# A change to a kernel

A Trainium2 kernel in raw Bass. Each change is traced through the code before it is run; then its result is given, and at the end why.

## The inputs

From the reference program:

~~~python
D_MODEL = 2048
BATCH = 1
SEQ = 256
DEPTH = 2
DEC_BATCH = 8
DEC_SEQ = 1
PAST_LEN = 2048
PAGE_SIZE = 128
MIX_WIDTH = D_MODEL
N_MEM = 256
MEM_HEADS = 4
MEM_HEAD_DIM = 128
MEM_WIDTH = MEM_HEADS * MEM_HEAD_DIM
TOK_WIDTH = MIX_WIDTH - MEM_WIDTH
FOX_HEAD_DIM = 128
FOX_HEADS = TOK_WIDTH // FOX_HEAD_DIM
RWKV_HEAD_DIM = 64
RWKV_HEADS = TOK_WIDTH // RWKV_HEAD_DIM
DECAY_LORA = 96
ICLR_LORA = 96
SHIFT_DIM = 3 * TOK_WIDTH + DECAY_LORA + ICLR_LORA
FOX_IN = 3 * TOK_WIDTH + FOX_HEADS + MEM_WIDTH + MIX_WIDTH
RWKV_IN = SHIFT_DIM + MEM_WIDTH + MIX_WIDTH
FOX_SPLITS = (TOK_WIDTH, 2 * TOK_WIDTH, 3 * TOK_WIDTH, 3 * TOK_WIDTH + FOX_HEADS, 3 * TOK_WIDTH + FOX_HEADS + MEM_WIDTH)
RWKV_SPLITS = (SHIFT_DIM, SHIFT_DIM + MEM_WIDTH)
SHIFT_SPLITS = (TOK_WIDTH, 2 * TOK_WIDTH, 3 * TOK_WIDTH, 3 * TOK_WIDTH + DECAY_LORA)
N_FOX_LAYERS = (DEPTH + 1) // 2
N_RWKV_LAYERS = DEPTH // 2
Q_BLOCK = 128
RMS_EPS = 1e-6
GN_EPS = 64e-5
NEG_INF = -1e30
~~~

The reference program's inputs, by name, type and shape:

~~~text
x_prompt: float32 [1, 256, 2048]
x_sample: float32 [8, 1, 2048]
cache_fox_k: float32 [1, 160, 128, 12, 128]
cache_fox_v: float32 [1, 160, 128, 12, 128]
cache_fox_logf: float32 [1, 160, 128, 12]
cache_mem_k: float32 [2, 8, 256, 4, 128]
cache_mem_v: float32 [2, 8, 256, 4, 128]
state_rwkv_wkv: float32 [1, 8, 24, 64, 64]
state_rwkv_shift: float32 [1, 8, 1, 4800]
page_table: int32 [8, 16]
mem_prompt: float32 [1, 256, 2048]
g_pre: float32 [2, 2048]
g_post: float32 [2, 2048]
g_mem: float32 [2, 2048]
w_mem: float32 [2, 2048, 1024]
w_o: float32 [2, 2048, 2048]
fox_w_in: float32 [1, 2048, 7180]
fox_b_f: float32 [1, 12]
rwkv_w_in: float32 [1, 2048, 7360]
rwkv_mu: float32 [1, 4800]
rwkv_w0: float32 [1, 1536]
rwkv_w_w2: float32 [1, 96, 1536]
rwkv_a0: float32 [1, 1536]
rwkv_w_a2: float32 [1, 96, 1536]
rwkv_k_k: float32 [1, 1536]
rwkv_k_a: float32 [1, 1536]
rwkv_r_k: float32 [1, 1536]
rwkv_ln_w: float32 [1, 1536]
rwkv_ln_b: float32 [1, 1536]
~~~

## The kernel

This version passes the check below. Parts that the changes do not touch are left out, as marked.

~~~python
from contextlib import ExitStack
import numpy as np
import concourse.bass as bass
from concourse import mybir
F32 = mybir.dt.float32
I32 = mybir.dt.int32
ALU = mybir.AluOpType
ACT = mybir.ActivationFunctionType
AX = mybir.AxisListType
P = 128
D = 2048
KT = D // P
NPR = 256
NS = 8
T = NPR + NS
# ... lines 16 to 21 left out
RP = 12
LORA = 96
SHT = 38
U = 256
RW = 3 * P
RUNIT = KT * RW
# ... lines 28 to 30 left out
VUNIT = OFF_SH + 3 * NS
KRING = 4
VRING = 4
AR = 11930
# ... lines 35 to 38 left out
BLK = 16
MU_R, MU_K, MU_V, W0, A0, K_K, K_A, R_K = range(8)
C_ID, C_ONE, C_BO, C_TRI, C_CAUS = 0, 128, 384, 512, 640
C_I64 = 768
C_REV = C_I64 + 64
C_N = C_REV + 128
# ... lines 45 to 70 left out
UNITS = [("wq", n, "q", 2 * n) for n in range(6)] + [("wqm0", n, "qm", 2 * n) for n in range(2)]
# ... lines 72 to 78 left out
    for name, unit, kind in (("wkv", 2 * n, "k"), ("wkv", 2 * n + 1, "v")):
# ... lines 80 to 104 left out
M_LORA, M_QM1, M_RKV, M_G1, M_WO1 = 88, 90, 94, 130, 146
# ... lines 106 to 108 left out
TH = T // 2
# ... lines 110 to 121 left out
KST = [sum(NPG[:n]) for n in range(N_STREAMS + 1)]
NK = KST[-1]
# ... lines 124 to 128 left out
    turn, at = divmod(v - V_WIDE, KRING + VRING)
# ... lines 130 to 161 left out
G1_UNITS = (0, 1, 2, 4, 3, 5, 6, 7)
G1_TILES = [2 * v + t for v in G1_UNITS for t in range(2)]
G1_KEPT = 6
EARLY_AT = {(RP - 2 + n // 12, n % 12): [n] for n in range(25)}
# ... lines 166 to 171 stand in the diff
LAST_FILL = NK + 8
def steps_of_slots():
    weight = [0.6 if n < FIRST else 0.7 if n < VSLOT[0] else 1.0 if n < NK - NS else 0.55 for n in range(LAST_FILL)]
    ends = [sum(weight[:n + 1]) / sum(weight) for n in range(LAST_FILL)]
    out, spent = [[] for _ in range(SLOTS)], 0.0
    for x in STEPS0:
        for part in [(*x, n) for n in range(4)] if x[0] == "unit" else [x]:
            out[min(sum(e <= spent / TOTAL0 + 1e-9 for e in ends), SLOTS - 1)].append(part)
# ... lines 180 to 189 left out
def trunk_step(nc, I, O):
    ctx = ExitStack()
    with ctx:
        def sb(name, shape, dt=F32):
            return ctx.enter_context(nc.sbuf_tensor(name, shape, dt))
        sems = {}
        def sem(name):
            if name not in sems:
                sems[name] = ctx.enter_context(nc.semaphore(name))
            return sems[name]
        xT = sb("xT", [P, KT, T])
        qT = xT
        hT = sb("hT", [P, KT, T])
# ... lines 203 to 205 left out
        kvr = sb("kvr", [P, 2 * (RUNIT + VUNIT)])
        cst = sb("cst", [P, C_N])
# ... lines 208 to 217 left out
        arena = sb("arena", [P, AR])
        class Region:
            def __init__(self, ap, size):
                self.ap, self.size, self.at = ap, size, 0
            def take(self, *shape, parts=P):
                n = int(np.prod(shape))
                a = self.ap[0:parts, self.at:self.at + n]
                self.at += n
                assert self.at <= self.size, (self.at, self.size)
                if len(shape) == 1:
                    return a
                names = "abcd"[:len(shape)]
                return a.rearrange(f"p ({' '.join(names)}) -> p {' '.join(names)}",
                                   **{x: s for x, s in zip(names, shape)})
        psum = ctx.enter_context(nc.psum_tensor("psum", [P, 8, 512], F32))
        A, B, Wp, Y = (psum[:, n, :] for n in (2, 3, 4, 7))
# ... lines 234 to 240 left out
        ident = cst[:, C_ID:C_ID + P]
        ones = cst[:, C_ONE:C_ONE + P]
# ... lines 243 to 253 left out
        S = r0.take(2, PAGES * FH)
# ... lines 255 to 295 left out
        def unit_full(u):
            if u in (2, 3):
                return sem(f"g_full{u - 2}"), 16
# ... lines 299 to 305 left out
        r1 = Region(arena, AR)
# ... lines 307 to 313 left out
        late2_at = r1.at
# ... lines 315 to 328 left out
        CT = r1.take(P)
        Cn = r1.take(P)
        SA = r1.take(P)
        ST = r1.take(P)
        S0p = r1.take(P)
        sc4 = r1.take(2, 4)
        hs4 = r1.take(4)
        ys = r1.take(2, NS)
        rh = r1.take(NS, 2)
        Wq = r1.take(4, 64)
# ... lines 339 to 344 stand in the diff
        Pp1 = rg.take(2, NPR)
        PT1 = rg.take(2, NPR)
        rg1 = Region(gflat, KT * T)
        NM = rg1.take(2, 4, P)
        TU = vmr[:, :, :, :].rearrange("p a b c -> p (a b c)").rearrange("p (q n) -> p q n", q=4)
        bk = Region(kmT[:, :, :].rearrange("p h t -> p (h t)"), MH * NMEM)
        Nb, Ub, Tb = (bk.take(BLK, BLK, parts=32) for _ in range(3))
        tb = bk.take(64, parts=32)
# ... lines 353 to 370 left out
        SM1 = rl2.take(2, 32)
        PM1 = rl2.take(96)
        mx1, dg1, ps1 = (rl2.take(32) for _ in range(3))
        rden1, o11 = (rl2.take(NS, MH) for _ in range(2))
        m121 = rl2.take(1)
        gunit = kvr[:, 0:3 * KT * U].rearrange("p (r n) -> p r n", r=3)
        wsum = wring[:, :, :].rearrange("p a (s k n) -> p a s k n", s=4, k=KT // 2)
        tsum = hT[:, :, :].rearrange("p k t -> p (k t)").rearrange("p (s k t) -> p s k t", s=4, k=KT // 2)
        u1, u2, u3, u4 = (arena[:, n * TH:(n + 1) * TH] for n in range(4))
        RESIDUAL = [(0, 1), (1, 2), (2, 4), (4, 6), (6, 8), (8, 12), (12, 14), (14, 16)]
        SUMS_LEFT = 5
        ADDED = [(0, 2, True), (2, 4, True), (4, 7, True), (7, 10, False), (10, 13, False), (13, 15, False), (15, 16, False)]
        ADD_BANKS = (0, 1, 3, 4, 5, 6, 7)
        def few_slot(i):
# ... lines 385 to 391 stand in the diff
                late_full(v + 8)
        def few_weights(i):
            w = gunit[:, few_slot(i), :].rearrange("p (k n) -> p k n", k=KT)
            lo, hi = w[:, 0:KT // 2, :], w[:, KT // 2:KT, :]
            return lo[:, :, 0:P], hi[:, :, 0:P], lo[:, :, P:U], hi[:, :, P:U]
        def few_inputs():
            lo, hi = gT[:, 0:KT // 2, :], gT[:, KT // 2:KT, :]
            return lo[:, :, 0:TH], lo[:, :, TH:T], hi[:, :, 0:TH], hi[:, :, TH:T]
        def few_bank(i, q):
            return psum[:, 2 + 3 * ((i + 1) % 2) + q // 3, q % 3 * TH:(q % 3 + 1) * TH]
        LATE = {n + EARLY: [("q", n + 1)] for n in range(1, NS - 1)}
        LATE[EARLY] = [("q", 0), ("q", 1)]
        LATE.update({22: [("max", 0)], 23: [("spread", 0)], 24: [("values", 0)], 25: [("den", 0)], 26: [("out", 0)],
                     27: [("values", 1)], 29: [("out", 1)]})
        def gate_at(n):
            return sg[:, n, :] if n < G1_KEPT else gT[:, n, :]
# ... lines 408 to 418 left out
        class Chain:
            def __init__(self, eng, name):
                self.eng, self.s, self.n, self.i, self.per = eng, sem(name), 0, None, 0
            def do(self, ins):
                self.n += 1
                ins.then_inc(self.s, 1)
                self.eng.wait_ge(self.s, val(self.i, self.per, self.n))
            def enter(self, i, per):
                self.i, self.per, self.n0 = i, per, self.n
            def leave(self, count):
                assert self.n - self.n0 == self.per, f"{self.n - self.n0} steps an iteration, not {self.per}"
                self.n, self.i = self.n0 + count * self.per, None
        FS = 128 + 16 + 32 + 32
        near = nc.dram_tensor("near", (4, 8, BLK * BLK), F32, kind="Internal").ap()
# ... lines 433 to 438 stand in the diff
            sp.dma_start(gvec[:, :, :, :].rearrange("p a l k -> p (a l k)"), I["gvec"]).then_inc(sem("vec_in"), 16)
            for c in range(4):
                sp.dma_start(xT[:, 4 * c:4 * c + 4, :], I["xT"][:, 4 * c:4 * c + 4, :]).then_inc(sem(f"x_quarter{c}"), 16)
                part = slice(4 * c * U, (4 * c + 4) * U)
                sp.dma_start(wring[:, 0, part], I["wq"][0][:, part]).then_inc(sem(f"proj_in{c}"), 16)
            sp.dma_start(cst[:, :], I["consts"]).then_inc(sem("const_in"), 16)
            def unit(arr, index, slot, full=None):
                dst = wring[:, slot, :]
                if isinstance(index, int):
                    src = arr[index]
                else:
                    src = arr[bass.ds(index, 1)].rearrange("a p n -> (a p) n")
                sp.dma_start(dst[:, 0:src.shape[1]], src).then_inc(sem(full or f"proj_in{2 + slot}"), 16)
            for u, (name, index, kind, first) in enumerate(UNITS):
                if kind == "wo" and index >= PLAIN0:
                    sp.wait_ge(sem("v_used"), NK)
                    if index >= PLAIN0 + 3:
                        sp.wait_ge(sem("p_done"), M_WO0 + 2 * (index - 3) + 2)
                    slot = (index - PLAIN0) % 3
                    sp.dma_start(gunit[:, slot, :], I[name][index]).then_inc(sem(f"g_full{slot}"), 16)
                    continue
                if u in (2, 3):
                    sp.dma_start(unit_at(u), I[name][index]).then_inc(unit_full(u)[0], 16)
                    continue
                if u >= 4:
                    sp.wait_ge(sem("p_done"), 2 * u - 2 if u >= 6 else 2 * u - 6)
                if u:
                    unit(I[name], index, u % 2, f"w0_full{u % 2}")
                if u == 5:
                    sp.wait_ge(sem("p_done"), 8)
                    sp.dma_start(gflat[:, 0:KT * NMEM], I["memT"].rearrange("p k t -> p (k t)")).then_inc(sem("mem_in"), 16)
                if u == 1:
                    sp.dma_start(bf[:, :], I["bf"]).then_inc(sem("vec_in2"), 16)
                    sp.dma_start(muL[:, :], I["muL"]).then_inc(sem("vec_in2"), 16)
                    sp.dma_start(lnv[:, :, :].rearrange("p a b -> p (a b)"), I["lnv"]).then_inc(sem("vec_in2"), 16)
                    sp.dma_start(shL[:, :, :], I["shL"]).then_inc(sem("vec_in2"), 16)
                if (kind, first) == ("wo", 0):
# ... lines 476 to 479 left out
                    sp.dma_start(xT[:, :, :], I["xT"]).then_inc(sem("x_in2"), 16)
            sp.wait_ge(sem("p_done"), M_LORA - 2)
            for n in range(2):
                sp.dma_start(wring[:, 0, n * KT * LORA:(n + 1) * KT * LORA], I["wl"][n]).then_inc(sem("proj_in2"), 16)
            sp.wait_ge(sem("p_done"), M_LORA)
            unit(I["wqm1"], 0, 1)
            def pair(index, name, dst, full):
                src = I[name][index] if isinstance(index, int) else I[name][bass.ds(index, 1)].rearrange("a p n -> (a p) n")
                sp.dma_start(dst, src).then_inc(sem(full), 16)
# ... lines 489 to 491 left out
            sp.wait_ge(sem("p_done"), M_LORA + 2)
# ... lines 493 to 496 left out
            sp.wait_ge(sem("p_done"), M_QM1 + 4)
            sp.dma_start(masks, I["masks"]).then_inc(sem("masks_in"), 16)
            def blocks(n):
# ... lines 500 to 505 left out
                sp.wait_ge(sem("fs_out"), n + 1)
                sp.dma_start(solvedU.rearrange("q b n -> (q b) n"), Ub.rearrange("p s t -> p (s t)")).then_inc(sem("fs"), 16)
                sp.dma_start(solvedT.rearrange("q b n -> (q b) n"), Tb.rearrange("p s t -> p (s t)")).then_inc(sem("fs"), 16)
# ... lines 509 to 516 stand in the diff
                    sp.wait_ge(sem("prepared"), o + 1)
                    pair(o + 2, "vrkv", vunit[:, o % 2, :], f"v1_full{o % 2}")
                    sp.wait_ge(sem(f"pair_stored{o % 2}"), 16 * (o // 2 + 1))
                    pair(o + 2, "s0", s0[:, o % 2, :], f"s0_full{o % 2}")
                if o == RP - 3:
                    late_unit(0)
                if o == RP - 2:
                    late_unit(1)
                    late_unit(2)
                if o + 3 < RP:
                    sp.wait_ge(sem("p_done"), M_RKV + 3 * (o + 2))
# ... lines 528 to 546 left out
        def _(pool):
            pool.dma_start(pts[:, :], I["pt"].rearrange("(a b) -> a b", a=1)).then_inc(sem("pt_in"), 16)
            pool.dma_start(ptc[:, :], I["pt"].rearrange("(a b) -> a b", b=1)).then_inc(sem("pt_in"), 16)
# ... lines 550 to 553 left out
            def page(name, ring, full, n, stream, j):
                if stream == MS:
                    pool.dma_start(ring[:, n % KRING, 0:1024].rearrange("p (t n) -> p t n", t=2),
                                   I["cm" + name][j].rearrange("(t p) n -> p t n", p=P)).then_inc(sem(f"{full}{n % KRING}"), 16)
# ... lines 558 to 561 left out
            pool.wait_ge(sem("p_done"), 2)
            for slot in range(SLOTS):
# ... lines 564 to 568 left out
                if slot in V_EARLY:
                    n = V_EARLY[slot]
                    if n == 0:
                        pool.wait_ge(sem("p_done"), 6)
# ... lines 573 to 575 left out
                if slot in V_AT and V_AT[slot] >= VRING:
                    n = V_AT[slot]
                    i = STREAM_OF[n]
                    in_keys, _ = value_place(n)
                    if in_keys and n < V_WIDE + KRING:
                        pool.wait_ge(sem("k_used"), NK - V_WIDE - KRING + n + 1)
# ... lines 582 to 587 stand in the diff
                    if name == "cmv":
                        pool.wait_ge(sem("k_used"), NK + j + 1)
                    pool.dma_start(kpg[:, j, :].rearrange("p (t n) -> p t n", t=2), I[name][NS + j].rearrange("(t p) n -> p t n", p=P))\
                        .then_inc(sem(f"{full}{j % 4}"), 16)
        @block.tensor
        def _(pe):
            mm = nc.tensor.matmul
            def tile(m, rhs, n):
# ... lines 596 to 600 left out
                if bank < 2:
                    pe.wait_ge(sem("p_free"), m + 1)
                for k in range(KT):
                    last = mm(psum[:, bank, 0:n], w[:, k, t * P:(t + 1) * P], rhs[:, k, 0:n], start=(k == 0), stop=(k == KT - 1))
                last.then_inc(sem("p_done"), 1)
            def half_tile(m, half, rhs, n):
                u, t = m // 2, m % 2
                if half == 0:
                    if t == 0:
                        pe.wait_ge(*unit_full(u))
                    pe.wait_ge(sem("p_free"), m + 1)
# ... lines 612 to 614 left out
                if half:
                    last.then_inc(sem("p_done"), 1)
            def first_tiles():
                for c in range(4):
                    pe.wait_ge(sem(f"proj_in{c}"), 16)
                    pe.wait_ge(sem("h_out"), c + 1)
                    for t in range(2):
# ... lines 622 to 624 left out
                        if c == 3:
                            last.then_inc(sem("p_done"), 1)
            def lora_tiles():
                pe.wait_ge(sem("proj_in2"), 48)
                pe.wait_ge(sem("y_out"), 2 * FEW0)
                for k in range(KT):
                    pe.wait_ge(sem("h_out"), 8 + k + 1)
                    for t in range(2):
                        w = wring[:, 0, t * KT * LORA:(t + 1) * KT * LORA].rearrange("p (k n) -> p k n", k=KT)
                        last = mm(psum[0:LORA, 6 + t, 0:T], w[:, k, :], hT[:, k, :], start=(k == 0), stop=(k == KT - 1))
                        if k == KT - 1:
                            last.then_inc(sem("p_done"), 1)
# ... lines 637 to 646 left out
                    pe.wait_ge(sem("p_free"), m + 1 if t >= 2 else M_LORA + 2)
# ... lines 648 to 651 left out
                    last.then_inc(sem("p_done"), 1)
# ... lines 653 to 658 left out
                    pe.wait_ge(sem("p_free"), m + 1)
# ... lines 660 to 664 left out
                    last.then_inc(sem("p_done"), 1)
            def few_products(i):
# ... lines 667 to 670 left out
                t1, t2, t3, t4 = (tsum[:, n, :, :] for n in range(4))
# ... lines 672 to 695 left out
                product(Q3, s4, b22).then_inc(sem("p_done"), 2)
# ... lines 697 to 760 left out
                pe.wait_ge(sem("p_free"), M_OF[f"m{layer}", MH + h] + 1 + 2)
# ... lines 762 to 766 left out
                pe.wait_ge(sem("p_free"), M_OF["v", 2 * n + 1] + 1 + 2)
# ... lines 768 to 779 left out
            def step(name, *at):
                if name == "unit":
                    _, _, kind, first = UNITS[at[0]]
# ... lines 783 to 807 left out
                            pe.wait_ge(sem("p_free"), M_OF["m0", 3] + 1 + 2)
# ... lines 809 to 811 left out
                        pe.wait_ge(sem("p_free"), M_OF["k", h // 2 * 2 + 1] + 1 + 2)
                        scores(at[0], kvp[:, h % 2, 0:NPR], qT[:, h, 0:NPR], True)
                elif name == "T":
                    pe.wait_ge(sem(B_FREE["T", at[0]][0]), B_FREE["T", at[0]][1])
# ... lines 816 to 838 left out
                    pe.wait_ge(sem("p_free"), M_OF["q", 3] + 1 + 2)
                if n == 2 and c:
                    pe.wait_ge(sem("p_free"), M_OF["q", 4 * c + 3] + 1 + 2)
                if x == MS and c == 0:
                    pe.wait_ge(sem("p_free"), M_OF["qm", 3] + 1 + 2)
# ... lines 844 to 847 left out
            def largest(n):
# ... lines 849 to 853 left out
                nc.tensor.transpose(A[0:nh, 0:P], mx[:, 0:nh], ident).then_inc(sem("sm_mt"), 1)
            def spread_largest(n):
                nh = 32 if STREAMS[n] == MS else FH
                pe.wait_ge(sem("sm_dg"), n + 1)
                mm(A[:, 256:256 + nh], cst[0:nh, C_ONE:C_ONE + P], dg[0:nh, 0:nh], start=True, stop=True).then_inc(sem("sm_mb"), 1)
            def denominators(n):
                nh = 32 if STREAMS[n] == MS else FH
                pe.wait_ge(sem("sm_ps"), n + 1)
                mm(A[:, 256:256 + nh], ones, ps[:, 0:nh], start=True, stop=True).then_inc(sem("sm_den"), 1)
            def page_values(v):
# ... lines 864 to 886 left out
                last.then_inc(sem("v_used"), 1)
# ... lines 888 to 893 left out
            def late_step(name, n):
                if name == "q":
                    nth = CST[-1] + n
                    if n == 0:
                        pe.wait_ge(sem("pair_done"), RP)
                    pe.wait_ge(sem("qb_c"), nth)
                    for h in range(MH):
                        q = qT1[:, h, NPR + n:NPR + n + 1]
                        last = nc.tensor.transpose(Wp[:, h * P:(h + 1) * P], q.to_broadcast([P, P]), ident)
# ... lines 903 to 915 stand in the diff
                        pe.wait_ge(sem("ov_c"), OV_COPIES + 2)
                    for j in range(4 * n, 4 * n + 4):
                        pe.wait_ge(sem(f"v_full{j % 4}"), 16 * (V_FILLS + 4))
                        for t in range(2):
                            for h in range(MH):
                                last = mm(Vp[32 * h:32 * h + 32, (j % 4) * P:(j % 4 + 1) * P], PM1[:, t * 32 + 4 * j:t * 32 + 4 * j + 32],
                                          kpg[:, j, t * 512 + h * P:t * 512 + (h + 1) * P],
                                          start=(t == 0), stop=(t == 1), skip_group_check=True)
                    last.then_inc(sem("v_used"), 1)
                else:
                    pe.wait_ge(sem("ov_c"), OV_COPIES + 2 * n + 1)
                    for b in range(4):
                        last = nc.tensor.transpose(Vp[:, b * P:(b + 1) * P], ov1[:, b * P:(b + 1) * P], ident)
                    last.then_inc(sem("ov_t"), 1)
# ... lines 930 to 942 left out
            for u in range(QROWS):
                if u == 0:
# ... lines 945 to 947 left out
                    mm(A[:, 0:T], ones, oT[:, 4, 0:T], start=True, stop=True).then_inc(sem("n_ss"), 1)
# ... lines 949 to 991 left out
            def turn_of(o):
# ... lines 993 to 1004 left out
                        pe.wait_ge(sem("p_free"), m + 1)
# ... lines 1006 to 1011 left out
                        last.then_inc(sem("p_done"), 1)
# ... lines 1013 to 1147 left out
                if not prepare and fill:
                    heads = {0: "S0", 2: "T0 S1", 3: "O0", 4: "T1 S2", 5: "O1", 6: "T2 S3", 7: "O2", 8: "T3", 9: "O3"}
                    for n in range(12):
                        project_part(n)
                        for x in heads.get(n, "").split():
                            h = int(x[1])
                            nth = MH + FH + h
                            if x == "S0":
                                pe.wait_ge(sem("p_free"), M_QM1 + 4 + 2)
# ... lines 1157 to 1199 left out
                solved(1)
                project_part(11)
                outputs(1)
# ... lines 1203 to 1213 stand in the diff
            mm(A[:, 0:T], ones, acc1, start=True, stop=False)
            for n in range(2):
                pe.wait_ge(sem("n_sq"), 4 + n + 1)
                last = mm(A[:, 0:T], ones, sq1[:, n, :], start=False, stop=n == 1)
            last.then_inc(sem("n_ss"), 1)
            pe.wait_ge(sem("y_out"), 2 * (FEW0 + 8))
            for n, bank in enumerate(ADD_BANKS):
                mm(psum[:, bank, 0:T], ident, xT[:, n, :], start=True, stop=False)
            for n, bank in enumerate(ADD_BANKS):
                chunk = [k0 <= n < k1 for k0, k1, _ in ADDED].index(True)
                pe.wait_ge(sem("y_normed"), chunk + 1)
                mm(psum[:, bank, 0:T], ident, oT[:, n, :], start=False, stop=True).then_inc(sem("p_done"), 1)
        @block.scalar
        def _(act):
            ac = nc.scalar.activation
            act.dma_start(wfb, I["wf"]).then_inc(sem("wf_in"), 16)
            act.sem_inc(sem("p_free"), 2)
            def tile_out(i, per, m, dst, n, func=ACT.Copy, scale=1.0, width=P, then=None):
                act.wait_ge(sem("p_done"), val(i, per, m + 1))
                ac(dst, psum[0:width, m % 2, 0:n], func, scale=scale).then_inc(sem("p_free"), 1)
# ... lines 1234 to 1238 left out
            def output_tile(layer, j):
                sq, nth, n = (sq0, sq1)[layer], 16 * layer + j, TILES[layer][j]
                if layer == 0 and j < 2 * PLAIN0:
                    m = M_WO0 + j
                    act.wait_ge(sem("p_done"), m + 1)
# ... lines 1244 to 1246 left out
                    ac(sq[:, j % 2, :], psum[:, m % 2, 0:T], ACT.Square).then_inc(sem("p_free"), 1)
# ... lines 1248 to 1254 left out
                ac(oT[:, n, :], oT[:, n, :], ACT.Copy, scale=gpost(layer)[:, n:n + 1]).then_inc(sem("p_free"), 1)
            def memory_tile(layer, m, n):
# ... lines 1257 to 1260 left out
                act.wait_ge(sem("p_done"), m + 1)
                ac(kmT[:, n, :] if n < MH else mvT[:, n - MH, :], psum[:, m % 2, 0:NMEM], ACT.Copy).then_inc(sem("p_free"), 1)
                if n == 2 * MH - 1:
                    act.wait_ge(sem("p_free"), m + 1 + 2)
# ... lines 1265 to 1273 left out
                act.wait_ge(sem("p_done"), m + 1)
# ... lines 1275 to 1277 left out
                    act.wait_ge(sem("p_free"), m + 1 + 2)
# ... lines 1279 to 1298 left out
            def step(name, *at):
                if name == "unit":
                    _, _, kind, first = UNITS[at[0]]
# ... lines 1302 to 1309 left out
                                act.wait_ge(sem("p_done"), M_MEM1 + 1)
# ... lines 1311 to 1369 left out
                act.wait_ge(sem("sm_sub"), n + 1)
                if n >= 2:
                    act.wait_ge(sem("v_used"), KST[n - 1])
# ... lines 1373 to 1379 left out
                act.wait_ge(sem("v_used"), KST[n] + (4 * part + 4 if mem else PAGES))
                ac(ov[:, 0:w], Vp[:, 0:w], ACT.Copy).then_inc(sem("ov_c"), 1)
            def outputs_turned(n, part, nth):
                act.wait_ge(sem("ov_t"), nth + 1)
                if STREAMS[n] == MS:
                    src = Vp.rearrange("p (m c) -> p m c", m=4)[:, :, 0:100:33]
# ... lines 1386 to 1391 left out
            def late_step(name, n):
                if name == "q":
                    act.wait_ge(sem("qb_t"), CST[-1] + n + 1)
                    if n >= 3:
                        act.wait_ge(sem("k_used"), NK + n - 2)
                    ac(qb1[:, n % 3, :], Wp, ACT.Copy).then_inc(sem("qb_c"), 1)
                elif name == "spread":
                    act.wait_ge(sem("sm_sub"), N_STREAMS + 1)
                    ac(PM1[:, 0:64], SM1.rearrange("p t c -> p (t c)"), ACT.Exp).then_inc(sem("sm_e"), 1)
                elif name == "values":
                    act.wait_ge(sem("v_used"), NK + n + 1)
                    if n:
                        act.wait_ge(sem("ov_t"), OV_TURNS + n)
                    ac(ov1, Vp, ACT.Copy).then_inc(sem("ov_c"), 1)
                elif name == "out":
                    act.wait_ge(sem("ov_t"), OV_TURNS + n + 1)
                    src = Vp.rearrange("p (m c) -> p m c", m=4)[:, :, 0:100:33]
                    ac(o11[:, 4 * n:4 * n + 4, :], src, ACT.Copy).then_inc(sem("ov_c"), 1)
# ... lines 1410 to 1460 left out
            def turn_of(o):
# ... lines 1462 to 1483 left out
                    act.wait_ge(sem("p_done"), m + 1)
                    ac(pb[:, t, 1:T + 1], psum[:, m % 2, 0:T], ACT.Copy)
                    ac(shout[:, 3 * (o + 2) + t, :], psum[:, m % 2, NPR - 1:T], ACT.Copy)
                    ac(pm[:, t, :], psum[:, m % 2, 0:T], ACT.Copy, scale=om[:, b, t:t + 1]).then_inc(sem("p_free"), 1)
# ... lines 1488 to 1539 left out
                if prepare:
                    act.wait_ge(sem("kk_ss"), o + 2)
                    ac(kk, A[:, 0:T], ACT.Sqrt).then_inc(sem("kk_rt"), 1)
# ... lines 1543 to 1578 left out
                if prepare:
                    act.wait_ge(sem("ss_out"), o + 2)
                    act.dma_start(O["ws"][o + 1], s0[:, a, :]).then_inc(sem(f"pair_stored{a}"), 16)
                if solve:
                    act.wait_ge(sem("st_out"), o + 1)
                    act.dma_start(O["wp"][o], ST).then_inc(sem("pair_stored_p"), 16)
            for o in range(-2, RP + 1):
                turn_of(o)
# ... lines 1587 to 1597 stand in the diff
                    ac(eps[:, 1:2], eps[:, 1:2], ACT.Sqrt)
                output_tile(1, n)
            act.wait_ge(sem("n_ss"), 7)
            ac(rs1, A[:, 0:T], ACT.Sqrt, scale=1.0 / D, bias=eps[:, 0:1]).then_inc(sem("n_rt"), 1)
            for n, bank in enumerate(ADD_BANKS):
                act.wait_ge(sem("p_done"), M_WO1 + 16 + n + 1)
                ac(xT[:, n, :], psum[:, bank, 0:T], ACT.Copy).then_inc(sem("x_added"), 1)
            act.wait_ge(sem("stored_y"), 16 * len(ADDED))
            act.wait_ge(sem("stored_lf"), 16)
            act.wait_ge(sem("stored_sh"), 16)
            for j in range(2):
                act.wait_ge(sem(f"pair_stored{j}"), 16 * RP // 2)
            act.wait_ge(sem("pair_stored_p"), 16 * RP)
        @block.vector
        def _(dve):
# ... lines 1613 to 1615 left out
            def inverse_root(o, n, buf):
                dve.wait_ge(sem("n_ss"), o + 1)
                ts(buf[:, 0:n], A[:, 0:n], 1.0 / D, RMS_EPS, ALU.mult, ALU.add).then_inc(sem("n_ms"), 1)
# ... lines 1619 to 1687 left out
                    dve.wait_ge(sem("p_free"), M_OF["v", FH - 1] + 1 + 2)
# ... lines 1689 to 1697 left out
                    dve.wait_ge(sem("p_free"), M_OF["g", 4 * c + 3] + 1 + 2)
# ... lines 1699 to 1739 left out
            def largest(n):
# ... lines 1741 to 1747 left out
                v_.tensor_reduce(mx[:, 0:FH], over_pages(n, S[:, n % 2, :]), AX.X, ALU.max).then_inc(sem("sm_mx"), 1)
            def spread_largest(n):
                nh = 32 if STREAMS[n] == MS else FH
                dve.wait_ge(sem("sm_mt"), n + 1)
                ch.do(v_.tensor_reduce(m12[0:nh, :], A[0:nh, 0:P], AX.X, ALU.max))
                ts(dg[0:nh, 0:nh], ident[0:nh, 0:nh], m12[0:nh, 0:1], None, ALU.mult).then_inc(sem("sm_dg"), 1)
            def less_largest(n):
                dve.wait_ge(sem("sm_mb"), n + 1)
                if STREAMS[n] == MS:
                    tt(SM, SM, A[:, 256:288].unsqueeze(1).to_broadcast([P, 2, 32]), ALU.subtract).then_inc(sem("sm_sub"), 1)
# ... lines 1758 to 1761 left out
                tt(s3, s3, mb.unsqueeze(1).to_broadcast([P, PAGES, FH]), ALU.subtract).then_inc(sem("sm_sub"), 1)
            def sums(n):
                dve.wait_ge(sem("sm_e"), n + 1)
                if STREAMS[n] == MS:
                    v_.tensor_reduce(ps[:, 0:32], PM[:, 0:64].rearrange("p (t c) -> p c t", t=2), AX.X, ALU.add).then_inc(sem("sm_ps"), 1)
                    return
                v_.tensor_reduce(ps[:, 0:FH], over_pages(n, Ps[:, n % 2, 0:PAGES * FH]), AX.X, ALU.add).then_inc(sem("sm_ps"), 1)
            def denominators(n):
                dve.wait_ge(sem("sm_den"), n + 1)
                if STREAMS[n] == MS:
                    v_.reciprocal(rdenM.rearrange("p m h -> p (m h)"), A[:, 256:288]).then_inc(sem("sm_done"), 1)
                else:
                    v_.tensor_copy(D1[:, :, STREAMS[n]:STREAMS[n] + 1].rearrange("p h a -> p (h a)"),
                                   A[:, 256:256 + FH]).then_inc(sem("sm_done"), 1)
            def merge():
# ... lines 1777 to 1781 left out
                tt(e2, selfS, mall, ALU.subtract).then_inc(sem("mg_in"), 1)
# ... lines 1783 to 1789 left out
                ch.do(v_.reciprocal(den, den))
                ch.do(tt(oT[:, 0:FH, NPR:T], num, den, ALU.mult))
                dve.wait_ge(sem("gp_out"), 4)
                tt(gT[:, 0:FH, NPR:T], oT[:, 0:FH, NPR:T], gT[:, 0:FH, NPR:T], ALU.mult)
            def memory_outputs():
# ... lines 1795 to 1804 stand in the diff
                        for h in range(MH):
                            page = kpg[:, j, t * 512 + h * P:t * 512 + (h + 1) * P]
                            last = v_.tensor_tensor_reduce(page, page, qb1[:, j % 3, h * P:(h + 1) * P], 1.0, 0.0,
                                                           ALU.mult, ALU.add, SM1[:, t, 4 * j + h:4 * j + h + 1])
                    last.then_inc(sem("k_used"), 1)
# ... lines 1810 to 1826 stand in the diff
                rows4 = slice(4 * c, 4 * c + 4)
                dve.wait_ge(sem("p_free"), M_G1 + G1_ROWS[c] + 1 + 2)
                split = min(max(G1_KEPT, rows4.start), rows4.stop)
                for src, a, b in ((sg, rows4.start, split), (gT, split, rows4.stop)):
                    if a < b:
                        last = tt(gT[:, a:b, :], oT[:, a:b, :], src[:, a:b, :], ALU.mult)
                last.then_inc(sem("u_out"), 1)
            def input_sums(layer, part):
                b11, b12, b21, b22 = few_inputs()
                t1, t2, t3, t4 = (tsum[:, n, :, :] for n in range(4))
                done = lambda n: dve.wait_ge(sem("t_sum"), 4 * layer + n)
                if part == 0:
                    tt(t1, b12, b11, ALU.subtract).then_inc(sem("t_sum"), 1)
                    return
                done(1)
                tt(t2, b22, t1, ALU.subtract).then_inc(sem("t_sum"), 1)
                done(2)
                tt(t4, b21, t2, ALU.subtract).then_inc(sem("t_sum"), 1)
                tt(t3, b22, b12, ALU.subtract).then_inc(sem("t_sum"), 1)
            def weight_sums(i):
# ... lines 1847 to 1850 left out
                if layer == 0 or v >= 2:
                    dve.wait_ge(sem("p_done"), (M_WO0, M_WO1)[layer] + 2 * (v - 1))
                tt(s1, a21, a22, ALU.add).then_inc(sem("w_sum"), 1)
                tt(s3, a11, a21, ALU.subtract).then_inc(sem("w_sum"), 1)
                dve.wait_ge(sem("w_sum"), 4 * i + 1)
                tt(s2, s1, a11, ALU.subtract).then_inc(sem("w_sum"), 1)
                dve.wait_ge(sem("w_sum"), 4 * i + 3)
                tt(s4, a12, s2, ALU.subtract).then_inc(sem("w_sum"), 1)
            def joined(i):
                layer, v = FEW[i]
                y0, y1 = oT[:, 2 * v, :], oT[:, 2 * v + 1, :]
# ... lines 1862 to 1869 left out
                tt(y1[:, TH:T], u3, q(Q5), ALU.add).then_inc(sem("y_out"), 1)
                ch.do(tt(u4, u2, q(Q5), ALU.add))
                dve.wait_ge(sem("p_done"), (M_WO0, M_WO1)[layer] + 2 * v + 2)
                tt(y0[:, TH:T], u4, q(Q3), ALU.add).then_inc(sem("y_out"), 1)
# ... lines 1874 to 1900 left out
                dve.wait_ge(sem("p_free"), (M_WO0, M_WO1)[layer] + j + 1 + 2)
# ... lines 1902 to 1946 left out
                dve.wait_ge(sem("p_done"), m + 1)
                stt(qT[:, n, :], psum[:, m + 4 if 2 <= m < 4 else m % 2, 0:T], SCALE, rs, ALU.mult, ALU.mult).then_inc(sem("p_free"), 1)
# ... lines 1949 to 1958 left out
            dve.wait_ge(sem("p_done"), 2 * QROWS)
# ... lines 1960 to 2019 left out
                dve.wait_ge(sem("p_done"), M_LORA + t + 1)
                tt(pb[0:LORA, t, 1:T + 1], psum[0:LORA, 6 + t, 0:T], inv2[0:LORA], ALU.mult).then_inc(sem("p_free"), 1)
            dve.wait_ge(sem("p_free"), M_LORA + 2 + 2)
# ... lines 2023 to 2032 left out
                            dve.wait_ge(sem("p_done"), M_QM1 + 4)
                        rows4 = hT[:, 4 * c:4 * c + 4, :]
                        tt(rows4, rows4, inv2.unsqueeze(1).to_broadcast([P, 4, T]), ALU.mult).then_inc(sem("h_out"), 1)
                dve.wait_ge(sem("p_done"), M_QM1 + t + 1)
                stt(qT1[:, t, :], psum[:, (M_QM1 + t) % 2, 0:T], SCALE, inv2, ALU.mult, ALU.mult).then_inc(sem("p_free"), 1)
            dve.wait_ge(sem("lr_out"), 1)
            dve.wait_ge(sem("p_free"), M_QM1 + 4 + 2)
# ... lines 2040 to 2042 left out
            def turn_of(o):
# ... lines 2044 to 2066 left out
                    dve.wait_ge(sem("p_free"), M_RKV + 3 * (o + 1) + 3 + 2)
# ... lines 2068 to 2111 left out
                def blocks():
                    dve.wait_ge(sem("fs"), FS * (o + 1) + 144)
                    for c in range(1, BLK - 1):
                        if c == BLK // 2:
                            scaled_state()
                        step_ = tb[:, 0:c * (BLK - 1 - c)].rearrange("p (i t) -> p i t", i=c)
# ... lines 2118 to 2190 left out
                if solve:
                    dve.wait_ge(sem("y_y"), 2 * o + 2)
                    v_.tensor_copy(yT[:, 0:P], Y[:, P:2 * P])
                    v_.tensor_copy(yT[:, P:NPR], Wp[:, P:2 * P])
                    v_.tensor_copy(yT[:, NPR:T], ys[:, b, :]).then_inc(sem("gn_in"), 1)
                    dve.wait_ge(sem("pair_stored_p"), 16 * o)
                    dve.wait_ge(sem("st_in"), o + 1)
                    ch.do(tt(ST, S0p, Xp[:, 256 + P:512], ALU.add))
                    stt(ST, ST, sc4[:, b, 3:4], blockones, ALU.mult, ALU.mult).then_inc(sem("st_out"), 1)
            dve.wait_ge(sem("masks_in"), 16)
# ... lines 2201 to 2208 stand in the diff
            gated(3)
            dve.wait_ge(sem("u_out"), 5)
            input_sums(1, 1)
            few_units(1)
            dve.wait_ge(sem("p_free"), M_WO1 + 16 + 2)
            dve.wait_ge(sem("n_rt"), 5)
            ch.do(v_.reciprocal(rs1, rs1))
            for k0, k1, on_pe in ADDED:
                if on_pe:
                    tt(oT[:, k0:k1, :], oT[:, k0:k1, :], rs1.unsqueeze(1).to_broadcast([P, k1 - k0, T]), ALU.mult)\
# ... lines 2219 to 2223 left out
def kernel(**inputs):
# ... lines 2225 to 2245 left out
    at = 3 * tw + FH
# ... lines 2247 to 2252 left out
    at = 3 * tw + 2 * LORA
# ... lines 2254 to 2280 left out
    arrays, I, O = {}, {}, {}
    for n, a in A_.items():
        a = np.ascontiguousarray(a)
        arrays["in_" + n] = a
        I[n] = nc.dram_tensor("in_" + n, a.shape, mybir.dt.from_np(a.dtype), kind="ExternalInput").ap()
    for n, shape in _OUTS.items():
        O[n] = nc.dram_tensor("out_" + n, shape, F32, kind="ExternalOutput").ap()
# ... lines 2288 to 2305 left out
~~~

## The check

Each version is built for the chip and then run in the instruction-level simulator with its race detector on. The run must end, and the outputs must be finite and agree with the reference within bounds. A version can fail by a data race, a semaphore race, a deadlock, NaN or inf, wrong values, a read of memory that it has not written, or a refusal by the build. The simulator fills memory that was never written with NaN and refuses most reads of bytes that still belong to an earlier tile.

## Change 1, to the kernel above

~~~diff
--- before.py
+++ after.py
@@ -166,6 +166,10 @@
 EARLY_AT[RP, 1], EARLY_AT[RP, 2] = [25, 26], [27]
 EARLY = 14
 G1_ROWS = [max(G1_TILES.index(n) for n in range(4 * c, 4 * c + 4)) for c in range(4)]
+SEVEN0, NSEVEN = 4, 4
+G11, GS1, G12, GS2, G22, GS3, GS4 = range(7)
+G_RANGE = {G11: (0, 0), G12: (8, 0), G22: (8, 1)}
+G_SUM = {GS1: 0, GS2: 1, GS3: 2, GS4: 3}
 OV_COPIES, OV_TURNS = c_, len(V_ENDS)
 COST = {"mn": 0.1, "mz": 0.1, "ms": 0.4, "lf": 4.0, "unit": 14.2, "S": 3.0, "T": 0.8, "O": 1.3, "vr": 0.8, "f": 3.0, "mr": 0.5, "self": 1.0, "gp": 0.3, "dm": 0.1, "fe": 0.0}
 TOTAL0 = sum(COST[x[0]] for x in STEPS0)
@@ -339,6 +343,7 @@
         shout = r1.take(SHT, 1 + NS)
         nm1, rsum1, rinv1 = (r1.take(2) for _ in range(3))
         rs1 = r1.take(T)
+        sg_at = r1.at
         sg = r1.take(G1_KEPT, T)
         sq1, acc1 = sx[:, 0:2, :], sx[:, 2, :]
         rg = Region(gflat, KT * T)
@@ -385,7 +390,8 @@
             layer, v = FEW[i]
             return (v - PLAIN0) % 3 if layer == 0 else (v + 8) % 3
         def late_full(v):
-            return sem(f"g_full{v % 3}"), (64, 48, 32)[v % 3] + 16 * (v // 3 + 1)
+            parts = sum(7 if SEVEN0 <= u < SEVEN0 + NSEVEN else 1 for u in range(v % 3, v + 1, 3))
+            return sem(f"g_full{v % 3}"), (64, 48, 32)[v % 3] + 16 * parts
         def few_full(i):
             layer, v = FEW[i]
             return (sem(f"g_full{few_slot(i)}"), 16 * ((v - PLAIN0) // 3 + 1 + (few_slot(i) < 2))) if layer == 0 else \
@@ -433,6 +439,16 @@
         solvedU = nc.dram_tensor("solved_u", (4, 8, BLK * BLK), F32, kind="Internal").ap()
         solvedT = nc.dram_tensor("solved_t", (4, 8, BLK * BLK), F32, kind="Internal").ap()
         vcols = nc.dram_tensor("vcols", (2, NS, 64), F32, kind="Internal").ap()
+        gsums = nc.dram_tensor("gsums", (NSEVEN, P, 4, 8 * P), F32, kind="Internal").ap()
+        def gate_item(u, j):
+            at = (4 + 7 * u + j) % 12 * 8 * P
+            return kvr[:, at:at + 8 * P].rearrange("p (k n) -> p k n", k=8)
+        def gate_bank(u, j):
+            return psum[:, ((0, 1, 3), (5, 7, 2), (0, 1, 3), (5, 7, 4))[u][j // 3], j % 3 * TH:(j % 3 + 1) * TH]
+        rs7 = Region(arena[:, late2_at + 2 * T:], AR - late2_at - 2 * T)
+        gsumT = rs7.take(4, KT // 2, TH)
+        g1u, g2u, g3u, g4u = (rs7.take(TH) for _ in range(4))
+        assert late2_at + 2 * T + rs7.at <= sg_at, (late2_at + 2 * T + rs7.at, sg_at)
         block = ctx.enter_context(nc.Block())
         @block.sync
         def _(sp):
@@ -509,8 +525,29 @@
                 sp.wait_ge(sem("fs"), FS * n + 176)
                 for u, src in ((1, solvedU), (0, solvedT)):
                     sp.dma_start(TUc[:, :, u, :], src.rearrange("q b (s t) -> (b s) q t", s=BLK)).then_inc(sem("fs"), 16)
+            def late_items(v):
+                u = v - SEVEN0
+                for j in range(7):
+                    g = 7 * u + j
+                    if g < 12:
+                        sp.wait_ge(sem("p_done"), M_G1 + (6 if g < 8 else 8))
+                    else:
+                        sp.wait_ge(sem("gs_mm"), g - 11)
+                    if j in G_SUM:
+                        sp.wait_ge(sem("gs_sum"), 16 * 8 * NSEVEN)
+                        src = gsums[u][:, G_SUM[j], :].rearrange("p (k n) -> p k n", k=8)
+                    else:
+                        k, t = G_RANGE[j]
+                        src = I["wg1"][G1_UNITS[v]].rearrange("p (k n) -> p k n", k=KT)[:, k:k + 8, t * P:(t + 1) * P]
+                    sp.dma_start(gate_item(u, j), src).then_inc(sem(f"g_full{v % 3}"), 16)
             def late_unit(v):
-                sp.wait_ge(sem("p_done"), M_G1 - 3 if v == 0 else M_G1 if v < 3 else M_G1 + 2 * (v - 3) + 2)
+                if SEVEN0 <= v < SEVEN0 + NSEVEN:
+                    late_items(v)
+                    return
+                if 8 <= v < 11:
+                    sp.wait_ge(sem("gs_mm"), 7 * NSEVEN - 4 * (10 - v))
+                else:
+                    sp.wait_ge(sem("p_done"), M_G1 - 3 if v == 0 else M_G1 if v < 3 else M_G1 + 2 * (v - 3) + 2)
                 sp.dma_start(gunit[:, v % 3, :], I["wg1"][G1_UNITS[v]] if v < 8 else I["wo1"][v - 8]).then_inc(sem(f"g_full{v % 3}"), 16)
             for o in range(-1, RP - 1):
                 if 0 <= o and o + 2 < RP:
@@ -582,6 +619,26 @@
                     else:
                         pool.wait_ge(sem("v_used"), n - (VRING if n < V_WIDE else KRING + VRING) + 1)
                     page("v", *((kring, "k_full") if in_keys else (vring, "v_full")), n, STREAMS[i], n - KST[i])
+            def gate_weights(u):
+                return I["wg1"][G1_UNITS[SEVEN0 + u]].rearrange("p (k n) -> p k n", k=KT)
+            def sum_at(u, n):
+                return gsums[u][:, n, :].rearrange("p (k n) -> p k n", k=8)
+            pool.wait_ge(sem("v_used"), NK)
+            for u in range(NSEVEN):
+                w = gate_weights(u)
+                for n, (k, t) in enumerate(((0, 1), (0, 0), (0, 0), (8, 0))):
+                    pool.dma_start(sum_at(u, n), w[:, k:k + 8, t * P:(t + 1) * P]).then_inc(sem("gs_sum"), 16)
+            pool.wait_ge(sem("gs_sum"), 16 * 4 * NSEVEN)
+            for u in range(NSEVEN):
+                w = gate_weights(u)
+                pool.dma_start(sum_at(u, 0), w[:, 8:16, P:U], accum_op=ALU.add).then_inc(sem("gs_sum"), 16)
+                pool.dma_start(sum_at(u, 2), w[:, 0:8, P:U], accum_op=ALU.add).then_inc(sem("gs_sum"), 16)
+            pool.wait_ge(sem("gs_sum"), 16 * 6 * NSEVEN)
+            for u in range(NSEVEN):
+                pool.dma_start(gsums[u][:, 1, :], gsums[u][:, 0, :], accum_op=ALU.add).then_inc(sem("gs_sum"), 16)
+            pool.wait_ge(sem("gs_sum"), 16 * 7 * NSEVEN)
+            for u in range(NSEVEN):
+                pool.dma_start(gsums[u][:, 3, :], gsums[u][:, 1, :], accum_op=ALU.add).then_inc(sem("gs_sum"), 16)
             pool.wait_ge(sem("y_y"), 2 * RP)
             for name, full in (("cmk", "k_full"), ("cmv", "v_full")):
                 for j in range(NS):
@@ -903,13 +960,13 @@
                     last.then_inc(sem("qb_t"), 1)
                 elif name == "max":
                     pe.wait_ge(sem("sm_mx"), N_STREAMS + 1)
-                    nc.tensor.transpose(A[0:32, 0:P], mx1, ident).then_inc(sem("sm_mt"), 1)
+                    nc.tensor.transpose(Wp[0:32, 0:P], mx1, ident).then_inc(sem("sm_mt"), 1)
                 elif name == "spread":
                     pe.wait_ge(sem("sm_dg"), N_STREAMS + 1)
-                    mm(A[:, 256:288], cst[0:32, C_ONE:C_ONE + P], dg1[0:32, :], start=True, stop=True).then_inc(sem("sm_mb"), 1)
+                    mm(Wp[:, 256:288], cst[0:32, C_ONE:C_ONE + P], dg1[0:32, :], start=True, stop=True).then_inc(sem("sm_mb"), 1)
                 elif name == "den":
                     pe.wait_ge(sem("sm_ps"), N_STREAMS + 1)
-                    mm(A[:, 256:288], ones, ps1, start=True, stop=True).then_inc(sem("sm_den"), 1)
+                    mm(Wp[:, 256:288], ones, ps1, start=True, stop=True).then_inc(sem("sm_den"), 1)
                 elif name == "values":
                     pe.wait_ge(sem("sm_e"), N_STREAMS + 1)
                     if n:
@@ -1203,11 +1260,36 @@
             pe.wait_ge(sem("lr_out"), 1)
             for o in range(-2, RP + 1):
                 turn_of(o)
-            for n in range(EARLY, 32):
+            def gate_products(u):
+                v = SEVEN0 + u
+                lo, hi = hT[:, 0:KT // 2, :], hT[:, KT // 2:KT, :]
+                t1, t2, t4, t3 = (gsumT[:, x, :, :] for x in range(4))
+                inputs = {G11: lo[:, :, 0:TH], GS1: t1, G12: hi[:, :, 0:TH], GS2: t2, G22: t4, GS3: t3, GS4: hi[:, :, TH:T]}
+                pe.wait_ge(*late_full(v))
+                if u == 0:
+                    pe.wait_ge(sem("p_free"), M_G1 + 2 * SEVEN0 + 2)
+                if u >= 2:
+                    pe.wait_ge(sem("gs_j"), u)
+                for j in range(7):
+                    if u == 0 and j == 1:
+                        pe.wait_ge(sem("gs_j"), 1)
+                    if u == 3 and j == 6:
+                        pe.wait_ge(sem("gs_j"), 4)
+                    w, x = gate_item(u, j), inputs[j]
+                    for k in range(KT // 2):
+                        last = mm(gate_bank(u, j), w[:, k, :], x[:, k, :], start=k == 0, stop=k == KT // 2 - 1)
+                    last.then_inc(sem("gs_mm"), 1)
+                    if j in (1, 3, 4, 6):
+                        for step_ in LATE.get(4 * v + (1, 3, 4, 6).index(j), ()):
+                            late_step(*step_)
+            for n in range(EARLY, 4 * SEVEN0):
                 late_part(2 * n)
                 late_part(2 * n + 1)
                 for x in LATE.get(n, ()):
                     late_step(*x)
+            for u in range(NSEVEN):
+                gate_products(u)
+                pe.sem_inc(sem("p_done"), 2)
             for i in range(FEW0, FEW0 + 8):
                 few_products(i)
             pe.wait_ge(sem("n_acc"), 6)
@@ -1587,11 +1669,19 @@
             act.wait_ge(sem("mix"), RP)
             act.dma_start(O["sh"], shout[:, :, :].rearrange("p a b -> p (a b)")).then_inc(sem("stored_sh"), 16)
             act.wait_ge(sem("pair_done"), RP)
+            def gate_unit(u):
+                act.wait_ge(sem("gs_j"), u + 2)
+                for t in range(2):
+                    g = gate_at(G1_TILES[2 * (SEVEN0 + u) + t])
+                    ac(g, g, ACT.Silu).then_inc(sem("p_free"), 1)
             for n in range(EARLY, 32):
-                if n % 2:
+                if n % 2 and n < 4 * SEVEN0:
                     tile_out(None, 1, M_G1 + n // 2, gate_at(G1_TILES[n // 2]), T, func=ACT.Silu)
                 for x in LATE.get(n, ()):
                     late_step(*x)
+                if n % 4 == 0 and n > 4 * SEVEN0:
+                    gate_unit(n // 4 - SEVEN0 - 1)
+            gate_unit(NSEVEN - 1)
             act.wait_ge(sem("u_out"), 5)
             for n in range(16):
                 if n == 14:
@@ -1795,10 +1885,37 @@
                 dve.wait_ge(sem("sm_done"), N_STREAMS)
                 dve.wait_ge(sem("ov_c"), V_COPIES[-1] + 4)
                 ch.do(tt(oT[:, FH:KT, NPR:T], o1M.rearrange("p m h -> p h m"), rdenM.rearrange("p m h -> p h m"), ALU.mult))
+            def gate_sums():
+                lo, hi = hT[:, 0:KT // 2, :], hT[:, KT // 2:KT, :]
+                t1, t2, t4, t3 = (gsumT[:, x, :, :] for x in range(4))
+                for a in range(2):
+                    dve.wait_ge(sem(f"pair_stored{a}"), 16 * RP // 2)
+                dve.wait_ge(sem("pair_stored_p"), 16 * RP)
+                dve.wait_ge(sem("stored_sh"), 16)
+                ch.do(tt(t1, lo[:, :, 0:TH], lo[:, :, TH:T], ALU.subtract))
+                ch.do(tt(t2, hi[:, :, TH:T], t1, ALU.add))
+                tt(t4, hi[:, :, 0:TH], t2, ALU.subtract)
+                tt(t3, lo[:, :, TH:T], hi[:, :, TH:T], ALU.subtract).then_inc(sem("gs_j"), 1)
+            def gate_joined(u):
+                y0, y1 = (gate_at(G1_TILES[2 * (SEVEN0 + u) + t]) for t in range(2))
+                q = lambda j: gate_bank(u, j)
+                dve.wait_ge(sem("gs_mm"), 7 * u + 3)
+                ch.do(v_.tensor_copy(g1u, q(G11)))
+                tt(y0[:, 0:TH], g1u, q(G12), ALU.add)
+                dve.wait_ge(sem("gs_mm"), 7 * u + 6)
+                ch.do(tt(g2u, q(GS2), g1u, ALU.subtract))
+                ch.do(tt(g3u, g2u, q(GS3), ALU.add))
+                ch.do(tt(g4u, q(GS1), g2u, ALU.subtract))
+                tt(y1[:, 0:TH], g3u, q(G22), ALU.add)
+                tt(y1[:, TH:T], g3u, q(GS1), ALU.subtract)
+                dve.wait_ge(sem("gs_mm"), 7 * u + 7)
+                tt(y0[:, TH:T], g4u, q(GS4), ALU.add).then_inc(sem("gs_j"), 1)
             def memory_samples():
                 n = N_STREAMS
                 v_.memset(PM1[:, 64:96], 0.0)
                 for j in range(NS):
+                    if j == NS - 1:
+                        gate_joined(0)
                     dve.wait_ge(sem(f"k_full{j % 4}"), 16 * (K_FILLS + 4))
                     dve.wait_ge(sem("qb_c"), CST[-1] + j + 1)
                     for t in range(2):
@@ -1810,17 +1927,19 @@
                 dve.wait_ge(sem("k_used"), NK + NS)
                 v_.tensor_reduce(mx1, SM1.rearrange("p t c -> p c t"), AX.X, ALU.max).then_inc(sem("sm_mx"), 1)
                 dve.wait_ge(sem("sm_mt"), n + 1)
-                ch.do(v_.tensor_reduce(m121[0:32, :], A[0:32, 0:P], AX.X, ALU.max))
+                ch.do(v_.tensor_reduce(m121[0:32, :], Wp[0:32, 0:P], AX.X, ALU.max))
                 ts(dg1[0:32, :], ident[0:32, 0:32], m121[0:32, 0:1], None, ALU.mult).then_inc(sem("sm_dg"), 1)
                 gated(0)
                 dve.wait_ge(sem("sm_mb"), n + 1)
-                tt(SM1, SM1, A[:, 256:288].unsqueeze(1).to_broadcast([P, 2, 32]), ALU.subtract).then_inc(sem("sm_sub"), 1)
+                tt(SM1, SM1, Wp[:, 256:288].unsqueeze(1).to_broadcast([P, 2, 32]), ALU.subtract).then_inc(sem("sm_sub"), 1)
                 dve.wait_ge(sem("sm_e"), n + 1)
                 v_.tensor_reduce(ps1, PM1[:, 0:64].rearrange("p (t c) -> p c t", t=2), AX.X, ALU.add).then_inc(sem("sm_ps"), 1)
+                gate_joined(1)
                 gated(1)
                 dve.wait_ge(sem("sm_den"), n + 1)
-                ch.do(v_.reciprocal(rden1.rearrange("p m h -> p (m h)"), A[:, 256:288]))
+                ch.do(v_.reciprocal(rden1.rearrange("p m h -> p (m h)"), Wp[:, 256:288]))
                 gated(2)
+                gate_joined(2)
                 dve.wait_ge(sem("ov_c"), OV_COPIES + 4)
                 ch.do(tt(oT[:, FH:KT, NPR:T], o11.rearrange("p m h -> p h m"), rden1.rearrange("p m h -> p h m"), ALU.mult))
             def gated(c):
@@ -2201,8 +2320,10 @@
             for o in range(-1, RP + 1):
                 turn_of(o)
             dve.wait_ge(sem("pair_done"), RP)
+            gate_sums()
             memory_samples()
             weight_sums(FEW0)
+            gate_joined(3)
             dve.wait_ge(sem("u_out"), 3)
             dve.wait_ge(sem("p_done"), M_WO1)
             input_sums(1, 0)
~~~

### Trace

1. Hunks in order.
 - Constants: SEVEN0=4, NSEVEN=4 and item numbers 0..6.
 - `sg_at` marks the arena offset before `sg`.
 - `late_full` counts 7 loads per unit for v 4..7.
 - `gsums` is DRAM; `gate_item` is a 12-slot ring in `kvr`; `gate_bank` uses PSUM 0,1,3 / 5,7,2 / 0,1,3 / 5,7,4; `gsumT` and `g1u..g4u` lie in `arena`.
 - SP: `late_items`, and new waits for v 8..10.
 - Pool: 32 DMAs build the weight sums on `gs_sum`.
 - PE late steps move from A (bank 2) to Wp (bank 4).
 - PE `gate_products` replaces the late parts from n=16, with `gs_mm` and `sem_inc(p_done, 2)`.
 - ACT: `gate_unit`. DVE: `gate_sums`, four `gate_joined` calls, Wp reads.

2. Is the algebra right? Write A11=(0,0), A12=(8,0), A21=(0,1), A22=(8,1). Pool gives S1=A21+A22, S2=A11+S1, S3=A11+A21, S4=A12+S2. DVE gives t1=b11-b12, t2=b22+t1, t4=b21-t2, t3=b12-b22.
 - y0 left: A11b11+A12b21, as required.
 - g3u = S2t2-A11b11+S3t3 = A21b11+A22t2. Adding A22t4 gives A21b11+A22b21, as required.
 - y1 right: g3u-S1t1 = A21b12+A22b22, as required.
 - g4u = S1t1-g2u = A11b12-A11b22-(A21+A22)b22. Adding S4b22 gives A11b12+A12b22, as required.
 The unpacking `t1, t2, t4, t3` is the same on both engines, and `inputs` pairs GS3 with t3 and G22 with t4.

3. Do the accumulating DMAs see finished data? Counts are 16, then 8, 4 and 4 DMAs, so 256, 384, 448 and 512. The waits `16 * 4 * NSEVEN`, `6`, `7` and SP's `8` equal these full totals. The Trainium skill's DMA page says an accumulate must wait for the earlier DMA's semaphore and must be issued from GpSimd; both hold. Each stage touches distinct sums, and S2 and S3 are read by nothing in the stage that writes them.

4. Is the ring overwritten early? The slot is (4+g)%12. g 0..7 land in slots 4..11, the old units v=1 and v=2, behind p_done M_G1+6. g 8..11 land in slots 0..3, v=3's unit, behind M_G1+8. For g≥12 the wait `gs_mm` ≥ g-11 means item g-12 is done. At the end, v=8 (slots 8..11, last item g=19) waits for 20; v=9 (last g=23) for 24; v=10 (g=27) for 28. v=11 waits for p_done M_G1+18, which is the end of v=8's product. Every reuse follows the last reader.

5. Can another load meet a `g_full` wait? v=4 waits 48+16*8 on g_full1. v=7's first item is g=21, behind gs_mm ≥ 10, while v=4's wait precedes gs_mm 1. v=5 and v=8 share g_full2: v=8 loads only after gs_mm 20. v=6 shares with v=3, already consumed, and with v=9, behind 24. Each wait needs the full total of all loads so far, so no partial count satisfies it.

6. PSUM reuse. u0 starts after p_free M_G1+10: with the initial 2, tiles M_G1+0..7 are drained from banks 0 and 1. From j=1 on, gs_j≥1 puts PE behind every DVE turn. u2 reuses 0,1,3 after gs_j≥2, which is `gate_joined(0)`. u3 reuses 5 and 7 after gs_j≥3; bank 4 at j=6 waits for gs_j≥4. The last DVE Wp read, the reciprocal, precedes `gate_joined(2)`, which sets 4. Bank 2 at u1 j=6 no longer meets "max" or "den", since they moved. DVE reads bank 0 or 5 after gs_mm 7u+3, when PE has gone on to the next bank. Each instruction has only one PSUM input.

7. Vp's bank is defined in lines left out; the new banks avoid 6. Does `few_products(FEW0)` collide? The `late_full` bases give 7 layer-0 units, so PLAIN0=1, FEW0=7 and banks 2,3,4. Banks 2 and 3 were read by `gate_joined(1)` and `(2)`, before gs_j 4, for which PE waited. Bank 4 still holds u3's GS4 for `gate_joined(3)`. It takes q=6; products on b21, b22 or the t sums need DVE work that comes after `gate_joined(3)`. The order of products is left out, so this closes only for those.

8. `pe.sem_inc(sem("p_done"), 2)` is sequencer work and can fire before the matmuls end. Who trusts it? DVE waits for p_done M_WO1 before overwriting `tsum` in hT. `gate_joined(3)` has already waited for gs_mm 28 on the same engine, so those matmuls are complete. PE stood behind p_free from the last late tile, so the sem_inc cannot mix with older matmul increments. ACT's `gate_unit` uses gs_j, not p_done.

9. Deadlock walk.
 - q3..q6 run in u0; `gate_joined(0)` before sample 7 needs gs_mm 7, which precedes q6 on PE.
 - ACT copies q7 at n=20 (needs k_used NK+5), then waits for gs_j 2, which needs only samples 0..6.
 - PE stops at n=22 for sm_mx; DVE reaches it after q7.
 - Spread at n=23 ends u1; ACT's exp gives sm_e; `gate_joined(1)` has gs_mm 14 and sets 3.
 - ACT at n=24 copies values 0, then passes gs_j 3. `gated(1)` needs tile index 9, from `gate_unit(0)`; `gated(2)` needs index 11, from `gate_unit(1)`.
 - `gate_joined(2)` needs gs_mm 21; PE's n=27 is behind ACT's out 0 at n=26, reachable.
 - u3 j=6 needs gs_j 4, set before DVE waits for ov_c+4, which ACT supplies at n=29 after `gate_unit(2)`.
 - `weight_sums` needs v=8, loaded behind gs_mm 20. `gate_joined(3)` follows, then `gate_unit(3)` before u_out 5.
 No cycle.

10. DVE hazards. Dependent steps use `ch.do`: t1, t2, g1u, g2u, g3u, g4u. Independent writes to y rely on VectorE's strict FIFO before the gs_j increment on the last one. Targets are tiles 6,7,10..15, all at or above G1_KEPT, in gT. gT's earlier scratch (Pp1, NM) belongs to the pair turns, behind the pair_done wait.

11. Arena overlap. `rs7` takes 4*8*132+4*132 = 4752 columns and may cover ST, `shout` and turn scratch. ST and `shout` are DMA sources; `gate_sums` waits for `pair_stored{a}` 96, `pair_stored_p` 192 and `stored_sh` 16. rs1 is written only after the few units, later than the last g4u read. The assert bounds the region at `sg_at`; its sum needs lines left out. Where `rl2` and qb1 lie is also left out, so their distance from late2_at+528 cannot be checked here.

12. Weighing: no printed line shows a fault. The riskiest new accesses are the arena reuse, closed for the stores by the four DMA waits, and bank 4 at u3 j=6, closed by `pe.wait_ge(sem("gs_j"), 4)`. The remaining doubt lies in `rl2`'s place and the order in `few_products`; an overlap there would most likely appear as a data race. The forecast is a pass.

Verdict before the run: it passes the check (chance of passing: 72 in 100).

### Result

The version passed the check.

## Why change 1 passed

A near version failed with a data race:

~~~text
PsumBankConflict: PSUM bank conflict (core 0): DVE READ(psum) and the earlier PE WRITE(psum) both use PSUM bank 2, partitions 0-31, and nothing orders them: the earlier instruction is PE instruction #4715 and engine DVE is only synchronized with PE instructions through #4707.
Prior Instruction I-10517 :  PE Matmult out=[dt.float32@psum_set+1024:[[4096, 128], [1, 132]]] in=[dt.float32@gT_set+1848:[[4224, 128], [1, 132]], dt.float32@kvr_set+9984:[[12864, 128], [1, 128]]] start_tensor_calc=False stop_tensor_calc=True tile_size=(128, 128) tile_position=(0, 0) 
[cut]
~~~

From that version to this one:

~~~diff
--- before.py
+++ after.py
@@ -445,5 +445,5 @@
             return kvr[:, at:at + 8 * P].rearrange("p (k n) -> p k n", k=8)
         def gate_bank(u, j):
-            return psum[:, ((0, 1, 3), (5, 7, 2))[u % 2][j // 3], j % 3 * TH:(j % 3 + 1) * TH]
+            return psum[:, ((0, 1, 3), (5, 7, 2), (0, 1, 3), (5, 7, 4))[u][j // 3], j % 3 * TH:(j % 3 + 1) * TH]
         rs7 = Region(arena[:, late2_at + 2 * T:], AR - late2_at - 2 * T)
         gsumT = rs7.take(4, KT // 2, TH)
@@ -1274,4 +1274,6 @@
                     if u == 0 and j == 1:
                         pe.wait_ge(sem("gs_j"), 1)
+                    if u == 3 and j == 6:
+                        pe.wait_ge(sem("gs_j"), 4)
                     w, x = gate_item(u, j), inputs[j]
                     for k in range(KT // 2):
~~~

The easiest place to break is the bank of unit u=3's last product, GS4. `gate_joined(3)` reads it on DVE while PE may already run `few_products(FEW0)`. With FEW0=7, `few_bank` gives banks 2, 3 and 4.

The near version put GS4 of u=3 in bank 2. Its message names a PE write at psum+1024, which is bank 2. The operands are gT+1848 (7*264: k=7 of b11) and kvr+9984 (2*4096+7*256: k=7 of a11 in slot 2). That is the last of a product's eight matmuls, and 4715-4707=8. The DVE read is likely `q(GS4)` in `gate_joined(3)`, ordered only by `gs_mm` 28. That product needs no DVE work after that read.

Now `gate_bank` gives 4 for it. Bank 4 is few bank q=6 only. A product on b21, b22 or a t sum needs `gated(3)` or `input_sums`, which DVE issues after `gate_joined(3)`. Which product is q=6 stands in left-out lines.

`pe.wait_ge(sem("gs_j"), 4)` puts the write into bank 4 after the last DVE read of `Wp`, the reciprocal before `gate_joined(2)`.

The deciding rule, two engines on one bank and quadrant must be ordered, is in the Trainium skill's PSUM page and in the message.

On a chip. No chip run of this version is shown, and a pass in the simulator leaves that open.

The trace in hindsight. The forecast was right. Steps 6 and 7 decided it: they traced the bank reuse, the `gs_j` counts and the few-product banks 2, 3 and 4, and step 12 named bank 4 at u=3, j=6 as a riskiest access, the same product that the near version put in bank 2; the conflict there, against `few_products(FEW0)`, is the one step 7 examined. Step 7 rested on the left-out product order and Vp's bank, and step 11 on the left-out places of `rl2` and late2_at. The pass settles these open doubts for the simulator: no bank conflict and no arena overlap was reported.

To carry over. When PE work is added ahead of an existing product that writes fixed PSUM banks, list which bank each late DVE read uses and check that the next PE write to that bank waits on something after that read.
